# Transformer-style block: gated LRU and pooling mixer, gated FFN, embedding gate

A Trainium2 kernel in Tile, and a series of changes to it. Each change is traced through the code, then its result is given.

The kernel keeps activations transposed, as [128, 1024] tiles, and runs the large products either directly, mostly with `plain()`, or as seven Strassen-Winograd products with `strassen()`. Each fp32 operand of these products is split into a rounded part by `hi` on the Scalar engine and a remainder by `lo` on the Vector engine (v2 by `split_scaled`, on the same two engines), and `mm3` or `mm6` adds three of the four partial products in PSUM. `drive()` walks a list of units: for each one it issues the previous unit's `post`, loads weights ahead, calls `second()` and `first()` on coming weight operands, runs `pre` and background generators, and then emits the matmuls. Nearly all SBUF tiles share the 51 slots of tag "a", PSUM has eight one-bank tiles, and several intermediates go through DRAM. Semaphores come from tracked reads and writes in code order, so what the author must get right is the code order of in-place overwrites such as S3 over A11 or T1 over B11.

## The kernel

This version passes the check below.

~~~python
from collections import deque
from contextlib import ExitStack
import concourse.bass as bass
import concourse.tile as tile
from concourse import mybir
from concourse._compat import with_exitstack
F32 = mybir.dt.float32
BF16 = mybir.dt.bfloat16
F32R = mybir.dt.float32r
AF = mybir.ActivationFunctionType
ALU = mybir.AluOpType
ET = mybir.EngineType
P = 128
D = 1024
T = 1024
H = 512
KD = D // P
DFF = 2816
NJ = DFF // P
PLE = 256
KP = PLE // P
NG = 4
NH = 8
EPS = 1e-6
LRU_C = 8.0
NA = 51
NWARM = 10
NFIRST = 4
NHOLD = 4
CHUNKS = ((0, 3), (3, 7), (7, 11))
AHEAD = 3
LOADS = 2
RATE = 0.5
C_G1, C_BG, C_PS, C_CW, C_CB, C_BR, C_BI, C_LAM, C_G2, C_G3, C_GF = (
    0, 8, 24, 28, 60, 68, 76, 84, 92, 100, 108)
NCONST = 116
PRODUCT = {1: ("A11", "B11", "A"), 2: ("A12", "B21", "B"), 3: ("S4", "B22", "C"),
           4: ("A22", "T4", "A"), 5: ("S1", "T1", "C"), 6: ("S2", "T2", "A"), 7: ("S3", "T3", "A")}
class Unit:
    def __init__(self, wops, emit, post=None, pre=None, us=2.7):
        self.wops, self.emit, self.post, self.pre, self.us = wops, emit, post, pre, us
        self.ahead, self.loads = AHEAD, LOADS
        self.early = None
@with_exitstack
def hybrid_block(ctx: ExitStack, tc: tile.TileContext, xT, pT, vec, w_in, w_rgig, w_pool,
                 w_pproj, w_lru, w_out, w_fin, w_fout, w_pg, w_pp, outT):
    nc = tc.nc
    act, dve, pool, pe = nc.scalar, nc.vector, nc.gpsimd, nc.tensor
    cp = ctx.enter_context(tc.tile_pool(name="cp", bufs=1))
    ap_ = ctx.enter_context(tc.tile_pool(name="ap", bufs=1))
    dp = ctx.enter_context(tc.tile_pool(name="dp", bufs=1, space=bass.MemoryType.DRAM))
    pp = ctx.enter_context(tc.tile_pool(name="pp", bufs=8, space=bass.MemoryType.PSUM))
    ctx.enter_context(tc.manual_schedule(engines={ET.PE, ET.SP, ET.DVE, ET.Activation, ET.Pool}))
    def at(name, dt=F32):
        return ap_.tile([P, T], dt, name=name, tag="a", bufs=NA)
    def ps():
        return pp.tile([P, H], F32, name="ps", tag="ps")
    def spill(name):
        return dp.tile([P, T], F32, name=name, tag=name)
    LOW, HIGH = slice(0, H), slice(H, T)
    def store(out, x):
        pool.dma_start(out, x)
    warm = cp.tile([P, H], BF16, name="warm")
    dve.memset(warm, 1.0)
    wps = ps()
    for _ in range(NWARM):
        pe.matmul(wps, warm[:, :P], warm, start=True, stop=True)
    cv = cp.tile([P, NCONST], F32, name="cv")
    mean = cp.tile([P, 1], F32, name="mean")
    pool.memset(mean, 1.0 / D)
    ident = cp.tile([P, P], F32, name="ident")
    pool.memset(ident, 1.0)
    pool.affine_select(ident, ident, pattern=[[-1, P]], compare_op=ALU.is_equal, fill=0.0, base=0,
                       channel_multiplier=1)
    icnt = cp.tile([P, 16], F32, name="icnt")
    for t in range(16):
        pool.memset(icnt[:, t:t + 1], 1.0 / (t + 1))
    def col(base, i):
        return cv[:, base + i:base + i + 1]
    def hi(op, x):
        act.copy(op[:, :x.shape[1]], x)
    def lo(op, x):
        n = x.shape[1]
        dve.tensor_tensor(op[:, H:H + n], x, op[:, :n].bitcast(F32), ALU.subtract)
    def split(x, name):
        ops = at(name, F32R), at(name, F32R)
        for op, s in zip(ops, (LOW, HIGH)):
            hi(op, x[:, s])
        for op, s in zip(ops, (LOW, HIGH)):
            lo(op, x[:, s])
        return ops
    def split_scaled(x, scale, name):
        ops = at(name, F32R), at(name, F32R)
        for op, s in zip(ops, (LOW, HIGH)):
            act.activation(op[:, :H], x[:, s], AF.Copy, scale=scale)
        for op, s in zip(ops, (LOW, HIGH)):
            dve.scalar_tensor_tensor(op[:, H:], x[:, s], scale, op[:, :H].bitcast(F32), ALU.mult,
                                     ALU.subtract)
        return ops
    class Raw:
        def __init__(self, src):
            self.src, self.tile = src, None
        def load(self):
            if self.tile is None:
                n = self.src.shape[-1]
                self.tile = at("wr")
                nc.sync.dma_start(self.tile[:, :n], self.src)
    class Direct:
        def __init__(self, raw, a, b):
            self.raw, self.a, self.b = raw, a, b
        def load(self):
            self.raw.load()
        def first(self):
            self.x = self.raw.tile[:, self.a:self.b]
            self.op = at("w", F32R)
            hi(self.op, self.x)
        def second(self):
            lo(self.op, self.x)
            del self.x
    class PairOf:
        def __init__(self, src1, src2, shared, j):
            self.r1, self.r2 = Raw(src1), Raw(src2)
            self.shared, self.j = shared, j
            self.n = src1.shape[-1] // 2
        def place(self, name):
            n = self.n
            if name == "S2":
                t = self.shared[self.j // 2]
                return t[:, :n] if self.j % 2 == 0 else t[:, H:H + n]
            r, right = {"A11": (self.r1, 0), "S3": (self.r1, 0), "A12": (self.r1, 1), "S4": (self.r1, 1),
                        "A21": (self.r2, 0), "S1": (self.r2, 0), "A22": (self.r2, 1)}[name]
            return r.tile[:, right * n:(right + 1) * n]
        def operand(self, name):
            if name == "S2" and self.j // 2 not in self.shared:
                self.shared[self.j // 2] = at("s2")
            for f, out, a, b in {"S1": ((dve.tensor_sub, "S3", "A11", "A21"),
                                        (dve.tensor_add, "S1", "A21", "A22")),
                                 "S2": ((dve.tensor_sub, "S2", "A22", "S3"),),
                                 "S4": ((dve.tensor_sub, "S4", "A12", "S2"),)}.get(name, ()):
                f(self.place(out), self.place(a), self.place(b))
            return at("w", F32R), self.place(name)
    class Sum:
        def __init__(self, pair, name):
            self.pair, self.name = pair, name
        def load(self):
            if self.name in ("A11", "A12"):
                self.pair.r1.load()
            else:
                self.pair.r2.load()
        def first(self):
            self.op, self.x = self.pair.operand(self.name)
            hi(self.op, self.x)
        def second(self):
            lo(self.op, self.x)
            del self.x
    def mm3(bank, wop, c, xop, first, last, more=False):
        a, b = wop[:, c * P:(c + 1) * P], wop[:, H + c * P:H + (c + 1) * P]
        pe.matmul(bank, a, xop[:, :H], start=first, stop=False, skip_group_check=more)
        pe.matmul(bank, a, xop[:, H:], start=False, stop=False, skip_group_check=more)
        pe.matmul(bank, b, xop[:, :H], start=False, stop=last, skip_group_check=more)
    def mm6(banks, wop, c, xops, first, last):
        a, b = wop[:, c * P:(c + 1) * P], wop[:, H + c * P:H + (c + 1) * P]
        for w, s, f, e in ((a, LOW, first, False), (a, HIGH, False, False), (b, LOW, False, last)):
            for bank, xop in zip(banks, xops):
                pe.matmul(bank, w, xop[:, s], start=f, stop=e)
    background = deque()
    have = set()
    credit = [0.0]
    def step(g):
        try:
            return next(g)
        except StopIteration:
            background.remove(g)
            return 0.0
    def run_background(us):
        credit[0] = min(credit[0] + us, 3.0)
        waiting = []
        while credit[0] > 0:
            g = next((g for g in list(background)[:2] if g not in waiting), None)
            if g is None:
                return
            cost = step(g)
            if cost is None:
                waiting.append(g)
            else:
                credit[0] -= cost
                if g in background and len(background) > 1 and background[0] is g:
                    background[0], background[1] = background[1], background[0]
    def force(*keys):
        while any(k not in have for k in keys):
            assert background or inserted, keys
            for g in list(background)[:2]:
                step(g)
            while inserted:
                u = inserted.popleft()
                u.emit()
                u.post()
    def finish(g):
        for _ in g:
            pass
    units = []
    inserted = deque()
    def drive():
        wseq, place = [], {}
        for u in units:
            for w in u.wops:
                if id(w) not in place:
                    place[id(w)] = len(wseq)
                    wseq.append(w)
        loaded = made = done = 0
        at_w = -1
        before = None
        def after():
            if before is not None and before.post is not None:
                before.post()
        for u in units:
            while inserted:
                after()
                before = inserted.popleft()
                before.emit()
            after()
            before = u
            if u.early is not None:
                u.early()
            for w in u.wops:
                at_w = max(at_w, place[id(w)])
            last = min(at_w + u.ahead, len(wseq) - 1)
            while loaded < len(wseq) and loaded <= last + 1 + u.loads:
                wseq[loaded].load()
                loaded += 1
            while done < made and done <= last:
                wseq[done].second()
                done += 1
            while made < len(wseq) and made <= last + 1:
                wseq[made].first()
                made += 1
            while done <= at_w:
                wseq[done].second()
                done += 1
            if u.pre is not None:
                u.pre()
            run_background(u.us * RATE)
            u.emit()
        after()
    def add_square(x, ss, first):
        if first:
            act.activation(ss, x, AF.Square)
        else:
            sq = at("sq")
            act.activation(sq, x, AF.Square)
            dve.tensor_add(ss, ss, sq)
    class Rstd:
        def __init__(self, ss, t0=0, t1=T):
            self.ss, self.t0, self.t1, self.n = ss, t0, t1, (t1 - t0) // P
        def sums(self, last=None):
            n = self.n
            m = ps()
            for i in range(n):
                t = self.t0 + i * P
                pe.matmul(m[:, i:i + 1], self.ss[:, t:t + P], mean, start=True, stop=last is None)
                if last is not None:
                    pe.matmul(m[:, i:i + 1], last[:, i * P:(i + 1) * P], mean, start=False, stop=True)
            sm = cp.tile([P, 3, 8], F32, name="sm", tag="sm", bufs=3)
            v, r, t = (sm[:, i, :n] for i in range(3))
            dve.tensor_scalar(v, m[:, :n], EPS, None, ALU.add)
            act.activation(t, v, AF.Sqrt)
            dve.reciprocal(r, t)
            dve.tensor_mul(t, r, r)
            dve.tensor_mul(t, t, v)
            dve.tensor_scalar(t, t, -0.5, 1.5, ALU.mult, ALU.add)
            dve.tensor_mul(r, r, t)
            self.v, self.r = v, r
        def spread(self, r=None, keep=True):
            r = self.r if r is None else r
            rep = at("rstd") if keep else None
            for b in range(0, self.n, 4):
                bank = ps()
                n = min(4, self.n - b)
                for i in range(n):
                    pe.matmul(bank[:, i * P:(i + 1) * P],
                              r[:, b + i:b + i + 1].broadcast_to([P, P]), ident, start=True, stop=True)
                if not keep:
                    return bank
                act.copy(rep[:, self.t0 + b * P:self.t0 + (b + n) * P], bank[:, :n * P])
            return rep
    class Acts:
        def __init__(self, nk=4):
            self.op, self.a, self.b, self.done, self.nk = {}, {}, {}, set(), nk
            self.steps = [(n, k, s) for n in ORDER for k, s in
                          [(0, 0)] + [p for k in range(1, nk) for p in ((k, 0), (k - 1, 1))] + [(nk - 1, 1)]]
        def source(self, name, k):
            t = (self.b if name in ("B21", "B22") else self.a)[k]
            return t[:, HIGH if name in ("B22", "T3") else LOW]
        def run(self, name, k, second):
            if (name, k, second) in self.done:
                return
            self.done.add((name, k, second))
            x = self.source(name, k)
            if second:
                lo(self.op[name, k], x)
                return
            a = self.a[k]
            if name == "T1":
                dve.tensor_sub(x, a[:, HIGH], x)
            elif name == "T2":
                b = self.b[k]
                dve.tensor_sub(x, b[:, HIGH], x)
                dve.tensor_sub(a[:, HIGH], b[:, HIGH], a[:, HIGH])
            elif name == "T4":
                dve.tensor_sub(x, self.b[k][:, LOW], x)
            self.op[name, k] = at("x" + name, F32R)
            hi(self.op[name, k], x)
        def make(self, name, part=1.0):
            mine = [s for s in self.steps if s[0] == name]
            for s in mine[:-int(-len(mine) * part // 1)]:
                self.run(*s)
    ORDER = ("B11", "T1", "T2", "B21", "T3", "B22", "T4")
    QS = (1, 5, 6, 2, 7, 3, 4)
    def strassen(acts, pairs, out_of, pre=None, nk=4, last=None, groups=None):
        ws = []
        banks = {}
        outs = {}
        n = len(pairs)
        groups = groups or [3] + [2] * ((n - 6) // 2) + [3]
        for size in groups:
            shared = {}
            ws += [PairOf(*p, shared, j) for j, p in enumerate(pairs[len(ws):len(ws) + size])]
        def unit(i, q, where, j, size):
            wname, xname, bname = PRODUCT[q]
            w = Sum(ws[i], wname)
            def emit():
                if (i, bname) not in banks:
                    banks[i, bname] = ps()
                bank = banks[i, bname]
                first = q in (1, 2, 5)
                for k in range(nk):
                    mm3(bank, w.op, k, acts.op[xname, k], first and k == 0, k == nk - 1,
                        not first)
            def post():
                if i not in outs:
                    outs[i] = out_of(i)
                outs[i](q, banks[i, bname])
            u = Unit([w], emit, post, us=0.68 * nk)
            if pre is not None and where == 0:
                u.pre = lambda: pre(q, j, size)
            elif last is not None and where == len(groups) - 1:
                u.pre = lambda: last(q, j, size)
            return u
        i = 0
        for where, size in enumerate(groups):
            units.extend(unit(i + j, q, where, j, size) for q in QS for j in range(size))
            i += size
    def some_operands(acts, k, names):
        for name in names:
            if name == "T2":
                acts.run("T1", k, 0)
                acts.run("T1", k, 1)
            acts.run(name, k, 0)
            yield {"T1": 0.7, "T2": 1.4, "T4": 0.7}.get(name, 0.1)
            yield None
            acts.run(name, k, 1)
            yield 0.7
    def prepare(acts):
        def pre(q, j, size):
            at_q = QS.index(q)
            if j == 0:
                acts.make(ORDER[at_q])
            if at_q + 1 < len(ORDER):
                acts.make(ORDER[at_q + 1], part=(j + 1) / size)
        return pre
    class Plain:
        def __init__(self, then1, then2):
            self.then = then1, then2
            self.z, self.left = None, {2, 3}
        def __call__(self, q, bank):
            if self.z is None:
                self.z = at("z"), at("z")
            self.left.discard(q)
            z1, z2 = self.z
            if q == 1:
                act.copy(z1[:, LOW], bank)
            elif q == 2:
                dve.tensor_add(z1[:, LOW], z1[:, LOW], bank)
            elif q == 6:
                act.copy(z1[:, HIGH], bank)
            elif q == 3:
                dve.tensor_add(z1[:, HIGH], z1[:, HIGH], bank)
            elif q == 5:
                act.copy(z2[:, HIGH], bank)
            elif q == 7:
                dve.tensor_add(z2[:, HIGH], z2[:, HIGH], bank)
            else:
                act.copy(z2[:, LOW], bank)
                self.then[1](z2)
            if q in (2, 3) and not self.left:
                self.then[0](z1)
    ps_raw = [at("pr") for _ in range(KP)]
    xk = [at("x") for _ in range(KD)]
    wpp_ops = [Direct(Raw(w_pp[m]), 0, PLE) for m in range(KD)]
    act.dma_start(cv, vec)
    for k in range(KD):
        nc.sync.dma_start(xk[k], xT[k])
    for k in range(KP):
        nc.sync.dma_start(ps_raw[k], pT[k])
        wpp_ops[k].load()
    for k in range(KP, KD):
        wpp_ops[k].load()
    ss1 = at("ss")
    for k in range(KD):
        add_square(xk[k], ss1, k == 0)
    pops = [(at("p", F32R), at("p", F32R)) for _ in ps_raw]
    for k in range(KP):
        for i in (0, 1):
            for f in (hi, lo):
                f(pops[k][i], ps_raw[k][:, (LOW, HIGH)[i]])
        wpp_ops[k].first()
        wpp_ops[k].second()
    for w in wpp_ops[KP:]:
        w.first()
        w.second()
    e_spill = [spill(f"e{m}") for m in range(KD)]
    norm1 = Rstd(ss1)
    state = {}
    def ple_unit(m):
        banks = []
        w = wpp_ops[m]
        def emit():
            if m == 0:
                norm1.sums()
            banks.extend((ps(), ps()))
            for k in range(KP):
                if k == 1 and m == 2:
                    state["rstd1"] = norm1.spread()
                for bank, xop in zip(banks, pops[k]):
                    mm3(bank, w.op, k, xop, k == 0, k == KP - 1)
        def post():
            e = at("e")
            act.copy(e[:, LOW], banks[0])
            act.copy(e[:, HIGH], banks[1])
            store(e_spill[m], e)
        u = Unit([], emit, post)
        if m < 2:
            u.ahead, u.loads = -2, 6
        else:
            u.ahead = min(2 * m - 4, AHEAD)
        return u
    beside = [ple_unit(m) for m in range(NFIRST, KD)]
    for m in range(NFIRST):
        units.append(ple_unit(m))
    xa = Acts()
    def normed(x, g):
        dve.scalar_tensor_tensor(x, x, g, state["rstd1"], ALU.mult, ALU.mult)
    prepare_x = prepare(xa)
    def pre_z(q, j, size):
        if q == 1 and j:
            for k in (2 * j - 2, 2 * j - 1):
                normed(xk[4 + k], col(C_G1, 4 + k))
                xa.b[k] = xk[4 + k]
        prepare_x(q, j, size)
        if q == 4:
            have.add("xa")
    sc = cp.tile([P, 8, NH], F32, name="sc")
    e_, d_, s_, s2, acc, mx, nsp, psp = (sc[:, i, :] for i in range(8))
    def softplus():
        while "xa" not in have:
            yield None
        lam = cv[:, C_LAM:C_LAM + NH]
        act.activation(e_, lam, AF.Abs)
        act.activation(e_, e_, AF.Exp, scale=-1.0)
        pool.tensor_scalar(d_, e_, 2.0, None, ALU.add)
        yield None
        dve.reciprocal(d_, d_)
        pool.tensor_mul(s_, e_, d_)
        pool.tensor_mul(s2, s_, s_)
        pool.tensor_scalar(acc, s2, 1.0 / 17, 1.0 / 15, ALU.mult, ALU.add)
        for q in (13, 11, 9, 7, 5, 3, 1):
            pool.tensor_mul(acc, acc, s2)
            pool.tensor_scalar(acc, acc, 1.0 / q, None, ALU.add)
        pool.tensor_mul(acc, acc, s_)
        pool.tensor_scalar(mx, lam, -1.0, 0.0, ALU.mult, ALU.max)
        pool.tensor_add(acc, acc, acc)
        pool.tensor_add(acc, acc, mx)
        pool.tensor_scalar(nsp, acc, -LRU_C, None, ALU.mult)
        pool.tensor_scalar(psp, acc, LRU_C, None, ALU.mult)
        yield 0.4
    def kept_operands(a, b, out, k, key):
        acts = Acts(1)
        acts.a[0], acts.b[0] = a, b
        for name in ORDER:
            acts.run(name, 0, 0)
            yield {"T1": 0.7, "T2": 1.4, "T4": 0.7}.get(name, 0.1)
            yield None
            acts.run(name, 0, 1)
            store(out[name, k], acts.op.pop((name, 0)).bitcast(F32))
            yield 0.7
        have.add((key, k))
    class Loaded:
        def __init__(self, src, key, k0, n, order, begin, step):
            self.src, self.key, self.k0, self.op = src, key, k0, {}
            self.order, self.begin, self.step, self.units = order, begin, step, 0
        def load_some(self, every=False):
            n = len(self.order) if every else int((self.units - self.begin) / self.step) + 1
            self.units += 1
            for name, k in self.order[len(self.op):max(n, 0)]:
                force((self.key, self.k0 + k))
                self.op[name, k] = at("l" + name, F32R)
                nc.sync.dma_start(self.op[name, k].bitcast(F32), self.src[name, self.k0 + k])
    gl_spill = [spill(f"gl{c}") for c in range(NH)]
    y_spill = [spill(f"y{c}") for c in range(NH)]
    g_spill = [spill(f"g{i}") for i in range(16)]
    m_spill = [spill(f"mx{i}") for i in range(NG)]
    def chain(c, z):
        while "xa" not in have:
            yield None
        if c % 2:
            for _ in range(5):
                yield None
        xc = at("xc")
        act.activation(xc, z, AF.Identity, scale=col(C_CW, 3 * NH + c), bias=col(C_CB, c))
        yield None
        for j in (2, 1, 0):
            d = 3 - j
            dve.scalar_tensor_tensor(xc[:, d:], z[:, :T - d], col(C_CW, j * NH + c), xc[:, d:],
                                     ALU.mult, ALU.add)
            if j == 2:
                wr = at("wrg")[:, :2 * P]
                nc.sync.dma_start(wr, w_rgig[c])
            yield 1.3
        w = at("wrgo", F32R)
        xo = {0: at("xc0", F32R)}
        hi(w, wr)
        hi(xo[0], xc[:, LOW])
        yield None
        lo(w, wr)
        lo(xo[0], xc[:, LOW])
        yield 1.1
        r, ig = at("r"), at("ig")
        def half(h):
            banks = []
            def emit():
                banks.extend((ps(), ps()))
                for i in (0, 1):
                    mm3(banks[i], w, i, xo[h], True, True)
            def post():
                s = (LOW, HIGH)[h]
                act.activation(r[:, s], banks[0], AF.Sigmoid, bias=col(C_BR, c))
                act.activation(ig[:, s], banks[1], AF.Sigmoid, bias=col(C_BI, c))
                have.add(("rg", c, h))
            return Unit([], emit, post)
        yield None
        inserted.append(half(0))
        xo[1] = at("xc1", F32R)
        hi(xo[1], xc[:, HIGH])
        yield None
        lo(xo[1], xc[:, HIGH])
        yield 0.7
        yield None
        inserted.append(half(1))
        while ("rg", c, 1) not in have:
            yield None
        th, q = at("th"), at("q")
        act.activation(th, r, AF.Tanh, scale=psp[:, c:c + 1])
        act.activation(r, r, AF.Exp, scale=nsp[:, c:c + 1])
        act.activation(q, r, AF.Square)
        dve.tensor_mul(ig, ig, xc)
        yield 1.2
        yield None
        dve.scalar_tensor_tensor(th, q, 1.0, th, ALU.add, ALU.mult)
        dve.tensor_scalar(th, th, 0.0, None, ALU.max)
        yield 1.9
        act.activation(th, th, AF.Sqrt)
        pool.memset(th[:, 0:1], 1.0)
        while ("gl", c) not in have:
            yield None
        gl = at("gl")
        nc.sync.dma_start(gl, gl_spill[c])
        yield None
        dve.tensor_mul(ig, ig, th)
        yield 1.2
        dve.tensor_tensor_scan(ig, r, ig, 0.0, ALU.mult, ALU.add)
        yield 2.3
        dve.tensor_mul(ig, ig, gl)
        yield 1.2
        store(y_spill[c], ig)
        have.add(("y", c))
    wpo = {}
    def pooling(gi, z):
        while "xa" not in have:
            yield None
        w = 2 << gi
        cur = z
        for i in range(gi + 1):
            d = 1 << i
            nxt = at("ws")
            pool.tensor_copy(nxt[:, :d], cur[:, :d])
            dve.tensor_add(nxt[:, d:], cur[:, d:], cur[:, :T - d])
            cur = nxt
            yield 1.3
        wr = at("wrp")[:, :P]
        nc.sync.dma_start(wr, w_pool[:, gi * P:(gi + 1) * P])
        dve.tensor_mul(cur[:, :w], cur[:, :w], icnt[:, :w])
        dve.tensor_sub(cur[:, :w], cur[:, :w], z[:, :w])
        dve.scalar_tensor_tensor(cur[:, w:], cur[:, w:], 1.0 / w, z[:, w:], ALU.mult, ALU.subtract)
        yield 1.6
        wo = at("wpo", F32R)
        xo = {0: at("pl0", F32R)}
        hi(wo, wr)
        hi(xo[0], cur[:, LOW])
        yield None
        lo(wo, wr)
        lo(xo[0], cur[:, LOW])
        yield 0.9
        mx_ = at("mx")
        def half(h):
            bank = []
            def emit():
                bank.append(ps())
                mm3(bank[0], wo, 0, xo[h], True, True)
            def post():
                act.activation(mx_[:, (LOW, HIGH)[h]], bank[0], AF.Copy, scale=col(C_PS, gi))
                if h == 1:
                    store(m_spill[gi], mx_)
                    have.add(("mx", gi))
            return Unit([], emit, post)
        yield None
        inserted.append(half(0))
        xo[1] = at("pl1", F32R)
        hi(xo[1], cur[:, HIGH])
        yield None
        lo(xo[1], cur[:, HIGH])
        yield 0.7
        yield None
        inserted.append(half(1))
        yield 0.1
    ZP, ZL, ZG, ZS = 0, 4, 12, 20
    def then(i):
        def lru(z):
            background.append(chain(i - ZL, z))
            if i == ZL + NH - 1:
                background.append(begin_mixed())
        def pool_(z):
            background.append(pooling(i, z))
        def gelu(z):
            act.activation(z, z, AF.Gelu_apprx_tanh)
            store(gl_spill[i - ZG], z)
            have.add(("gl", i - ZG))
        def gate(z):
            act.activation(z, z, AF.Sigmoid, bias=col(C_BG, i - ZS))
            store(g_spill[i - ZS], z)
        return gate if i >= ZS else gelu if i >= ZG else lru if i >= ZL else pool_
    zs = []
    rest = [(ZS + i, ZS + i + 1) for i in range(0, 16, 2)]
    rest[1:1] = [(ZP, ZP + 1)]
    rest[3:3] = [(ZP + 2, ZP + 3)]
    for c in range(0, NH, 2):
        zs += [(ZL + c, ZL + c + 1), (ZG + c, ZG + c + 1)] + rest[:2]
        rest = rest[2:]
    zs += rest
    background.append(softplus())
    def last_z(q, j, size):
        if q == 6:
            have.add("free")
    strassen(xa, [(w_in[a], w_in[b]) for a, b in zs],
             lambda i: Plain(then(zs[i][0]), then(zs[i][1])), pre_z, last=last_z)
    def early():
        for k in range(4):
            normed(xk[k], col(C_G1, k))
            xa.a[k] = xk[k]
            xa.run("B11", k, 0)
            if k:
                xa.run("B11", k - 1, 1)
        xa.run("B11", 3, 1)
    units[NFIRST].early = early
    for i, u in enumerate(beside):
        units.insert(NFIRST + 1 + 2 * i, u)
    def plain(srcs, nk, xs_of, done, pre=None, side=1, order=None):
        order = order or range(nk)
        mine = {}
        for m, src in enumerate(srcs):
            raws = Raw(src)
            banks = {}
            parts = [(a, min(a + 4, nk)) for a in range(0, nk, 4)]
            for a, b in parts:
                w = Direct(raws, a * P, b * P)
                def emit(m=m, w=w, a=a, b=b, banks=banks):
                    if a == 0:
                        banks[m] = ps(), ps()
                    xs = xs_of()
                    for k in order[a:b]:
                        mm6(banks[m], w.op, k % 4, xs[k], k == order[0], k == order[-1])
                def post(m=m, b=b, banks=banks):
                    if b == nk:
                        done(m, banks[m])
                def before(m=m, a=a):
                    if pre is not None:
                        pre(m, a)
                mine[m, a] = Unit([w], emit, post, before, us=1.36 * (b - a))
        seq = [(m, a) for a, b in parts for m in range(side)]
        seq += [(m, a) for m in range(side, len(srcs)) for a, b in parts]
        units.extend(mine[i] for i in seq)
    mixed, ys = {}, {}
    t0 = {}
    gate_of = {}
    def load_gate(i):
        gate_of[i] = at("g")
        nc.sync.dma_start(gate_of[i], g_spill[i])
    def reload(src, into, key, name):
        x = at(name)
        nc.sync.dma_start(x, src)
        yield None
        yield None
        ops = into[key] = at(name, F32R), at(name, F32R)
        hi(ops[0], x[:, LOW])
        hi(ops[1], x[:, HIGH])
        yield None
        lo(ops[0], x[:, LOW])
        lo(ops[1], x[:, HIGH])
        have.add((name, "op", key))
        yield 1.4
    def begin_mixed():
        while "free" not in have or any(("mx", g) not in have for g in range(NG)):
            yield None
        for gi in range(NG):
            background.append(reload(m_spill[gi], mixed, gi, "mx"))
        load_gate(0)
    def pre_pproj(m, a):
        if m == 0:
            force(*[("y", c) for c in range(NH)], *[("mx", "op", g) for g in range(NG)])
            for c in range(NH):
                background.append(reload(y_spill[c], ys, c, "y"))
        if m + 1 < KD:
            load_gate(m + 1)
    def done_pproj(m, banks):
        g = gate_of.pop(m)
        for b, s in zip(banks, (LOW, HIGH)):
            dve.tensor_mul(g[:, s], g[:, s], b)
        t0[m] = g
    plain([w_pproj[m] for m in range(KD)], NG, lambda: mixed, done_pproj, pre_pproj)
    ma = Acts()
    def pre_lru(m, a):
        if m == 0 and a == 0:
            force(*[("y", "op", c) for c in range(4)])
            load_gate(8)
        if m == 0 and a == 4:
            force(*[("y", "op", c) for c in range(4, NH)])
        if a == 0 and m + 1 < KD:
            load_gate(8 + m + 1)
    def done_lru(m, banks):
        g = gate_of.pop(8 + m)
        for b, s in zip(banks, (LOW, HIGH)):
            dve.tensor_mul(g[:, s], g[:, s], b)
        dve.tensor_add(g, g, t0.pop(m))
        if m % 2 == 0:
            ma.a[m // 2] = g
            background.append(some_operands(ma, m // 2, ("B11", "T1")))
        else:
            ma.b[m // 2] = g
            background.append(some_operands(ma, m // 2, ("T2", "B21")))
    plain([w_lru[m] for m in range(KD)], KD, lambda: ys, done_lru, pre_lru, 2)
    h_spill = [spill(f"h{m}") for m in range(KD)]
    va = Acts()
    xr = {}
    def load_xr(m):
        xr[m] = at("xr")
        nc.sync.dma_start(xr[m], xT[m])
    prepare_m = prepare(ma)
    def loads_of_group(m0):
        def pre(q, j, size):
            i = QS.index(q)
            if m0 == 0:
                if i == 0 and j == 0:
                    state["ss2"] = at("ss")
                    state["rep1"] = norm1.spread()
                prepare_m(q, j, size)
            if j == 0 and i in (2, 3, 4, 5):
                load_xr(m0 + {2: 0, 3: 2, 4: 1, 5: 3}[i])
        return pre
    def residual(m):
        def then(z):
            h = xr.pop(m)
            dve.tensor_add(h, h, z)
            store(h_spill[m], h)
            v = at("v")
            dve.scalar_tensor_tensor(v, h, col(C_G2, m), state["rep1"], ALU.mult, ALU.mult)
            if m % 2 == 0:
                va.a[m // 2] = v
                background.append(some_operands(va, m // 2, ("B11", "T1")))
            else:
                va.b[m // 2] = v
                background.append(some_operands(va, m // 2, ("T2",)))
            add_square(h, state["ss2"], m == 0)
            if m == KD - 1:
                state["norm2"] = Rstd(state["ss2"])
        return then
    strassen(ma, [(w_out[2 * i], w_out[2 * i + 1]) for i in range(KD // 2)],
             lambda i: Plain(residual(2 * i), residual(2 * i + 1)), loads_of_group(0),
             last=loads_of_group(4), groups=[2, 2])
    f_spill = [spill(f"f{j}") for j in range(NJ)]
    prepare_v = prepare(va)
    def pre_fin(q, j, size):
        prepare_v(q, j, size)
        if q == 5 and j == 0:
            state["norm2"].sums()
            n2 = state["norm2"]
            ratio = cp.tile([P, 8], F32, name="ratio")
            dve.reciprocal(ratio, norm1.r)
            dve.tensor_mul(ratio, ratio, n2.r)
            state["ratio"] = ratio
        if q == 7 and j == 0:
            state["rep2"] = state["norm2"].spread(state["ratio"])
        if q == 4:
            have.add("va")
    class Gated:
        def __init__(self, j):
            self.j, self.g, self.u, self.left = j, None, None, 7
        def __call__(self, q, bank):
            if self.g is None:
                self.g, self.u = at("fg"), at("fu")
            g, u = self.g, self.u
            if q == 1:
                act.copy(g[:, LOW], bank)
            elif q == 2:
                dve.tensor_add(g[:, LOW], g[:, LOW], bank)
            elif q == 6:
                act.copy(g[:, HIGH], bank)
            elif q == 3:
                dve.tensor_add(g[:, HIGH], g[:, HIGH], bank)
            elif q == 5:
                act.copy(u[:, HIGH], bank)
            elif q == 7:
                dve.tensor_add(u[:, HIGH], u[:, HIGH], bank)
            else:
                dve.tensor_mul(u[:, LOW], bank, state["rep2"][:, LOW])
            self.left -= 1
            if not self.left:
                background.append(self.last())
        def last(self):
            while "va" not in have:
                yield None
            rep, g, u = state["rep2"], self.g, self.u
            dve.tensor_mul(g, g, rep)
            act.activation(g, g, AF.Silu)
            dve.tensor_mul(u[:, HIGH], u[:, HIGH], rep[:, HIGH])
            yield 1.9
            yield None
            dve.tensor_mul(u, u, g)
            f_tile[self.j] = u
            yield 1.2
            if self.j % 2:
                k = self.j // 2
                background.append(kept_operands(f_tile.pop(2 * k), f_tile.pop(2 * k + 1), f_spill, k, "f"))
    f_tile = {}
    f_spill = {(n, k): dp.tile([P, T], F32, name=f"f{n}_{k}", tag=f"f{n}_{k}")
               for n in ORDER for k in range(NJ // 2)}
    hs, v2 = {}, {}
    class Residual:
        def __init__(self, c, i):
            self.c, self.i, self.left = c, i, [4, 3]
            if c == 0:
                for m in (2 * i, 2 * i + 1):
                    hs[m] = at("h")
            elif c == 1:
                self.h = at("hr"), at("hr")
                for m, h in zip((2 * i, 2 * i + 1), self.h):
                    nc.sync.dma_start(h, h_spill[m])
        def __call__(self, q, bank):
            h = hs[2 * self.i], hs[2 * self.i + 1]
            for t, s in {1: ((0, LOW),), 2: ((0, LOW),), 6: ((0, HIGH),), 3: ((0, HIGH),),
                         5: ((1, HIGH),), 7: ((1, HIGH),), 4: ((1, LOW),)}[q]:
                if self.c == 0 and q in (1, 5, 6, 4):
                    act.copy(h[t][:, s], bank)
                else:
                    dve.tensor_add(h[t][:, s], h[t][:, s], bank)
                self.left[t] -= 1
                if not self.left[t] and self.c == 1:
                    dve.tensor_add(h[t], h[t], self.h[t])
                if not self.left[t] and self.c == len(CHUNKS) - 1:
                    complete.append(2 * self.i + t)
                    if "room" in have:
                        some_v2()
    complete = deque()
    def some_v2():
        while complete:
            done_fout(complete.popleft())
    def done_fout(m):
        if "ss3" not in state:
            state["ss3"] = at("ss")
            first = True
        else:
            first = False
        v2[m] = split_scaled(hs[m], col(C_G3, m), "v2")
        add_square(hs[m], state["ss3"], first)
    chunks = [Loaded(f_spill, "f", k0, k1 - k0, [(n, k) for n in ORDER for k in range(k1 - k0)],
                     4 if k0 == 0 else 3, 1.1 if k0 == 0 else 0.8) for k0, k1 in CHUNKS]
    def next_chunk(c):
        def last(q, j, size):
            if c < len(CHUNKS):
                chunks[c].load_some()
                return
            if q == QS[3]:
                have.add("room")
            if "room" in have and complete:
                done_fout(complete.popleft())
        return last
    strassen(va, [(w_fin[j], w_fin[NJ + j]) for j in range(NJ)], Gated, pre_fin,
             last=next_chunk(0))
    for c, (k0, k1) in enumerate(CHUNKS):
        def pre_fout(q, j, size, c=c):
            chunks[c].load_some()
        strassen(chunks[c], [(w_fout[2 * i, :, k0 * 2 * P:k1 * 2 * P],
                              w_fout[2 * i + 1, :, k0 * 2 * P:k1 * 2 * P]) for i in range(KD // 2)],
                 lambda i, c=c: Residual(c, i), pre_fout, k1 - k0, next_chunk(c + 1), [2, 2])
    def run_all():
        while background:
            for g in list(background)[:2]:
                step(g)
    es = {}
    def load_e(m):
        es[m] = at("e")
        nc.sync.dma_start(es[m], e_spill[m])
    def ple_gate(m, s, bank, ss, last=False):
        hm = hs[m][:, s]
        g = state["gp"] = at("pg")
        g = g[:, :H]
        dve.tensor_mul(g, bank, state["rstd3"][:, s])
        act.activation(g, g, AF.Sigmoid)
        some()
        dve.tensor_mul(g, g, es[m][:, s])
        dve.tensor_add(hm, hm, g)
        if m == 0:
            act.activation(ss[:, s], hm, AF.Square)
        else:
            sq = at("sq")[:, :H]
            act.activation(sq, hm, AF.Square)
            some()
            if last:
                return sq
            dve.tensor_add(ss[:, s], ss[:, s], sq)
    def put_out(rstd4, m, s):
        hm = hs[m][:, s]
        dve.scalar_tensor_tensor(hm, hm, col(C_GF, m), rstd4, ALU.mult, ALU.mult)
        nc.sync.dma_start(outT[m, :, s], hm)
    todo = deque()
    def some():
        if todo:
            put_out(*todo.popleft())
    def pre_pg(m, a):
        if m == 0 and a == 0:
            run_all()
            state["ss4"] = at("ss4")
            load_e(0)
            load_e(1)
        elif a == 0 and m + 1 < KD:
            load_e(m + 1)
        if m == 0 and a == 4:
            state["norm3"] = Rstd(state["ss3"])
            state["norm3"].sums()
    def done_pg(m, banks):
        if "rstd3" not in state:
            state["rstd3"] = state["norm3"].spread()
        for b, s in zip(banks, (LOW, HIGH)):
            ple_gate(m, s, b, state["ss4"])
    plain([w_pg[m] for m in range(KD - NHOLD)], KD, lambda: v2, done_pg, pre_pg, 3,
          (0, 1, 2, 3, 4, 6, 5, 7))
    tails = {}
    for m in range(KD - NHOLD, KD):
        r = Raw(w_pg[m])
        tails[m] = Direct(r, 0, H), Direct(r, H, T)
    halves = {}
    for p, s in enumerate((LOW, HIGH)):
        for m in range(KD - NHOLD, KD):
            bank = []
            def emit(p=p, m=m, bank=bank):
                bank.append(ps())
                for k in range(KD):
                    if p == 1 and m == KD - NHOLD and k == 5:
                        halves[0] = Rstd(state["ss4"], 0, H)
                        halves[0].sums()
                    mm3(bank[0], tails[m][k // 4].op, k % 4, v2[k][p], k == 0, k == KD - 1)
                if p == 1 and m == KD - NHOLD:
                    rep = halves[0].spread(keep=False)
                    todo.extend((rep, i, LOW) for i in range(KD))
            def post(p=p, m=m, s=s, bank=bank):
                end = p == 1 and m == KD - 1
                sq = ple_gate(m, s, bank[0], state["ss4"], end)
                if not end:
                    some()
                    return
                while todo:
                    some()
                n4 = Rstd(state["ss4"], H, T)
                n4.sums(sq)
                rep = n4.spread(keep=False)
                for i in range(KD):
                    put_out(rep, i, HIGH)
            def pre(p=p, m=m):
                if p == 0 and m + 1 < KD:
                    load_e(m + 1)
            units.append(Unit(list(tails[m]), emit, post, pre, us=5.4))
    drive()
def kernel(**inputs):
    import numpy as np
    import concourse.bacc as bacc
    from concourse.bass_utils import run_bass_kernel_spmd
    a = {k: np.asarray(v) for k, v in inputs.items()}
    def cols(v):
        return v.reshape(-1, P).T
    def tiles(w):
        k, m = w.shape
        return np.ascontiguousarray(
            w.reshape(k // P, P, m // P, P).transpose(2, 1, 0, 3)).reshape(m // P, P, k)
    vec = np.concatenate([
        cols(a["norm1_g"][0]), cols(a["b_gate"][0].reshape(-1)), cols(a["pool_scale"][0]),
        cols(a["conv_w"][0].reshape(-1)), cols(a["conv_b"][0]), cols(a["b_rg"][0].reshape(-1)),
        cols(a["b_ig"][0].reshape(-1)), cols(a["lru_lambda"][0]), cols(a["norm2_g"][0]),
        cols(a["ple_norm_g"][0]), cols(a["final_g"])], axis=1)
    def pairs(w):
        return w.reshape(KD // 2, 2, P, -1).transpose(1, 0, 2, 3).reshape(D, -1)
    blocks = [2 * k + i for k0, k1 in CHUNKS for i in (0, 1) for k in range(k0, k1)]
    arrays = {
        "xT": a["x"][0].T.reshape(KD, P, T),
        "pT": a["p"][0, 0].T.reshape(KP, P, T),
        "vec": vec,
        "w_in": tiles(a["w_in"][0]),
        "w_rgig": np.concatenate([a["w_rg"][0], a["w_ig"][0]], axis=2),
        "w_pool": a["pool_w"][0].transpose(1, 0, 2).reshape(P, NG * P),
        "w_pproj": tiles(a["pool_proj"][0]),
        "w_lru": tiles(a["lru_proj"][0]),
        "w_out": tiles(pairs(a["w_out"][0])),
        "w_fin": tiles(pairs(a["w_ffn_in"][0])),
        "w_fout": tiles(a["w_ffn_out"][0].reshape(NJ, P, D)[blocks].reshape(DFF, D)),
        "w_pg": tiles(a["w_ple_gate"][0]),
        "w_pp": tiles(a["w_ple_proj"][0]),
    }
    arrays = {k: np.ascontiguousarray(v) for k, v in arrays.items()}
    nc = bacc.Bacc("TRN2", target_bir_lowering=False, num_devices=1)
    args = [nc.dram_tensor(k, v.shape, F32, kind="ExternalInput").ap() for k, v in arrays.items()]
    args.append(nc.dram_tensor("outT", (KD, P, T), F32, kind="ExternalOutput").ap())
    with tile.TileContext(nc) as tc:
        hybrid_block(tc, *args)
    r = run_bass_kernel_spmd(nc, [arrays], core_ids=[0])
    got = np.asarray(r.results[0]["outT"])
    return np.ascontiguousarray(got.reshape(D, T).T).reshape(1, T, D)
~~~

## The check

Each version is built for the chip and then run in the instruction-level simulator with its race detector on. The run must end, and the outputs must be finite and agree with the reference within bounds. A version can fail by a data race (a PSUM bank conflict among them), a semaphore race, a deadlock, NaN or inf, wrong values, a read of memory that it has not written, or a refusal by the build. The simulator fills memory that was never written with NaN and refuses most reads of bytes that still belong to an earlier tile. Tile gives a tile its slot at its first write; tiles of one tag take their slots in the order in which the code first writes them, while other ready work may be reordered; a deadlock over slots is found when the kernel is built.

## Change 1, to the kernel above

~~~diff
--- before.py
+++ after.py
@@ -25,7 +25,6 @@
 LRU_C = 8.0
 NA = 51
 NWARM = 10
-NFIRST = 4
 NHOLD = 4
 CHUNKS = ((0, 3), (3, 7), (7, 11))
 AHEAD = 3
@@ -40,7 +39,6 @@
     def __init__(self, wops, emit, post=None, pre=None, us=2.7):
         self.wops, self.emit, self.post, self.pre, self.us = wops, emit, post, pre, us
         self.ahead, self.loads = AHEAD, LOADS
-        self.early = None
 @with_exitstack
 def hybrid_block(ctx: ExitStack, tc: tile.TileContext, xT, pT, vec, w_in, w_rgig, w_pool,
                  w_pproj, w_lru, w_out, w_fin, w_fout, w_pg, w_pp, outT):
@@ -220,8 +218,6 @@
                 before.emit()
             after()
             before = u
-            if u.early is not None:
-                u.early()
             for w in u.wops:
                 at_w = max(at_w, place[id(w)])
             last = min(at_w + u.ahead, len(wseq) - 1)
@@ -398,38 +394,38 @@
     xk = [at("x") for _ in range(KD)]
     wpp_ops = [Direct(Raw(w_pp[m]), 0, PLE) for m in range(KD)]
     act.dma_start(cv, vec)
-    for k in range(KD):
-        nc.sync.dma_start(xk[k], xT[k])
     for k in range(KP):
-        nc.sync.dma_start(ps_raw[k], pT[k])
+        nc.sync.dma_start(ps_raw[k][:, LOW], pT[k][:, LOW])
+        nc.sync.dma_start(ps_raw[k][:, HIGH], pT[k][:, HIGH])
         wpp_ops[k].load()
     for k in range(KP, KD):
         wpp_ops[k].load()
-    ss1 = at("ss")
     for k in range(KD):
-        add_square(xk[k], ss1, k == 0)
+        nc.sync.dma_start(xk[k], xT[k])
+    e_spill = [spill(f"e{m}") for m in range(KD)]
     pops = [(at("p", F32R), at("p", F32R)) for _ in ps_raw]
-    for k in range(KP):
-        for i in (0, 1):
+    for i in (0, 1):
+        for k in range(KP):
             for f in (hi, lo):
                 f(pops[k][i], ps_raw[k][:, (LOW, HIGH)[i]])
-        wpp_ops[k].first()
-        wpp_ops[k].second()
+            if i == 0:
+                wpp_ops[k].first()
+                wpp_ops[k].second()
     for w in wpp_ops[KP:]:
         w.first()
         w.second()
-    e_spill = [spill(f"e{m}") for m in range(KD)]
+    ss1 = at("ss")
     norm1 = Rstd(ss1)
     state = {}
     def ple_unit(m):
         banks = []
         w = wpp_ops[m]
         def emit():
-            if m == 0:
-                norm1.sums()
             banks.extend((ps(), ps()))
             for k in range(KP):
-                if k == 1 and m == 2:
+                if k == 1 and m == 5:
+                    norm1.sums()
+                if k == 1 and m == 7:
                     state["rstd1"] = norm1.spread()
                 for bank, xop in zip(banks, pops[k]):
                     mm3(bank, w.op, k, xop, k == 0, k == KP - 1)
@@ -438,20 +434,30 @@
             act.copy(e[:, LOW], banks[0])
             act.copy(e[:, HIGH], banks[1])
             store(e_spill[m], e)
-        u = Unit([], emit, post)
-        if m < 2:
-            u.ahead, u.loads = -2, 6
+        def pre():
+            if 1 <= m <= KD // 2:
+                for k in (2 * m - 2, 2 * m - 1):
+                    add_square(xk[k], ss1, k == 0)
+        u = Unit([], emit, post, pre)
+        if m < 6:
+            u.ahead, u.loads = -2, 7
         else:
-            u.ahead = min(2 * m - 4, AHEAD)
+            u.ahead = 2 * m - 11
         return u
-    beside = [ple_unit(m) for m in range(NFIRST, KD)]
-    for m in range(NFIRST):
+    for m in range(KD):
         units.append(ple_unit(m))
     xa = Acts()
     def normed(x, g):
         dve.scalar_tensor_tensor(x, x, g, state["rstd1"], ALU.mult, ALU.mult)
     prepare_x = prepare(xa)
     def pre_z(q, j, size):
+        if q == 1 and j == 0:
+            for k in range(4):
+                normed(xk[k], col(C_G1, k))
+                xa.a[k] = xk[k]
+                xa.run("B11", k, 0)
+                if k:
+                    xa.run("B11", k - 1, 1)
         if q == 1 and j:
             for k in (2 * j - 2, 2 * j - 1):
                 normed(xk[4 + k], col(C_G1, 4 + k))
@@ -662,17 +668,6 @@
             have.add("free")
     strassen(xa, [(w_in[a], w_in[b]) for a, b in zs],
              lambda i: Plain(then(zs[i][0]), then(zs[i][1])), pre_z, last=last_z)
-    def early():
-        for k in range(4):
-            normed(xk[k], col(C_G1, k))
-            xa.a[k] = xk[k]
-            xa.run("B11", k, 0)
-            if k:
-                xa.run("B11", k - 1, 1)
-        xa.run("B11", 3, 1)
-    units[NFIRST].early = early
-    for i, u in enumerate(beside):
-        units.insert(NFIRST + 1 + 2 * i, u)
     def plain(srcs, nk, xs_of, done, pre=None, side=1, order=None):
         order = order or range(nk)
         mine = {}
~~~

The change loads pT and w_pp before xT, runs all PLE units ahead of the first w_in product, and moves the squares, norm1 and the first B11 operands later. Two things are to be checked: whether ss1 holds the squares of all eight xk tiles when norm1.sums() reads it, and whether both halves of every B11 operand are written before the first product reads them.

`pre()` of PLE unit m calls `add_square` for `k in (2 * m - 2, 2 * m - 1)` when `1 <= m <= KD // 2`, so units 1 to 4 cover k = 0 to 7, two each. The k == 0 call writes ss1 with AF.Square and the other seven add to it. `norm1.sums()` stands in emit of unit 5, so all eight writes precede it in code, and its matmuls wait on the last tracked add. `norm1.spread()` follows in unit 7, before `normed` first uses `state["rstd1"]`.

`pre_z` at q == 1, j == 0 issues `xa.run("B11", k, 0)` for k = 0 to 3 and the second halves for k = 0 to 2. `prepare_x` then calls `acts.make(ORDER[at_q])` with part 1.0, whose eight steps leave only (3, 1) to run. T1, which overwrites the LOW columns of `a[k]` that B11 is read from, is made after that, and emit comes after pre.

The weight ramp also holds: unit 6 makes first(0) and first(1), and unit 7 calls second(0) and second(1) before first(3) writes S3 over A11 of pair 0.

Verdict: it passes the check.

Result: the version passed the check.

## Change 2, on top of change 1

~~~diff
--- before.py
+++ after.py
@@ -206,7 +206,7 @@
                     place[id(w)] = len(wseq)
                     wseq.append(w)
         loaded = made = done = 0
-        at_w = -1
+        at_w = 0
         before = None
         def after():
             if before is not None and before.post is not None:
@@ -310,8 +310,8 @@
             mine = [s for s in self.steps if s[0] == name]
             for s in mine[:-int(-len(mine) * part // 1)]:
                 self.run(*s)
-    ORDER = ("B11", "T1", "T2", "B21", "T3", "B22", "T4")
-    QS = (1, 5, 6, 2, 7, 3, 4)
+    ORDER = ("B11", "T1", "T2", "B21", "B22", "T3", "T4")
+    QS = (1, 5, 6, 2, 3, 7, 4)
     def strassen(acts, pairs, out_of, pre=None, nk=4, last=None, groups=None):
         ws = []
         banks = {}
@@ -348,9 +348,6 @@
             i += size
     def some_operands(acts, k, names):
         for name in names:
-            if name == "T2":
-                acts.run("T1", k, 0)
-                acts.run("T1", k, 1)
             acts.run(name, k, 0)
             yield {"T1": 0.7, "T2": 1.4, "T4": 0.7}.get(name, 0.1)
             yield None
@@ -439,10 +436,7 @@
                 for k in (2 * m - 2, 2 * m - 1):
                     add_square(xk[k], ss1, k == 0)
         u = Unit([], emit, post, pre)
-        if m < 6:
-            u.ahead, u.loads = -2, 7
-        else:
-            u.ahead = 2 * m - 11
+        u.ahead = -1 if m < 5 else 3 * m - 15
         return u
     for m in range(KD):
         units.append(ple_unit(m))
@@ -533,13 +527,16 @@
                 nc.sync.dma_start(wr, w_rgig[c])
             yield 1.3
         w = at("wrgo", F32R)
-        xo = {0: at("xc0", F32R)}
+        xo = at("xc0", F32R), at("xc1", F32R)
         hi(w, wr)
         hi(xo[0], xc[:, LOW])
+        hi(xo[1], xc[:, HIGH])
         yield None
         lo(w, wr)
         lo(xo[0], xc[:, LOW])
         yield 1.1
+        lo(xo[1], xc[:, HIGH])
+        yield 0.7
         r, ig = at("r"), at("ig")
         def half(h):
             banks = []
@@ -555,11 +552,6 @@
             return Unit([], emit, post)
         yield None
         inserted.append(half(0))
-        xo[1] = at("xc1", F32R)
-        hi(xo[1], xc[:, HIGH])
-        yield None
-        lo(xo[1], xc[:, HIGH])
-        yield 0.7
         yield None
         inserted.append(half(1))
         while ("rg", c, 1) not in have:
@@ -609,34 +601,27 @@
         dve.scalar_tensor_tensor(cur[:, w:], cur[:, w:], 1.0 / w, z[:, w:], ALU.mult, ALU.subtract)
         yield 1.6
         wo = at("wpo", F32R)
-        xo = {0: at("pl0", F32R)}
+        xo = at("pl0", F32R), at("pl1", F32R)
         hi(wo, wr)
         hi(xo[0], cur[:, LOW])
+        hi(xo[1], cur[:, HIGH])
         yield None
         lo(wo, wr)
         lo(xo[0], cur[:, LOW])
-        yield 0.9
+        lo(xo[1], cur[:, HIGH])
+        yield 1.6
+        banks = []
         mx_ = at("mx")
-        def half(h):
-            bank = []
-            def emit():
-                bank.append(ps())
-                mm3(bank[0], wo, 0, xo[h], True, True)
-            def post():
-                act.activation(mx_[:, (LOW, HIGH)[h]], bank[0], AF.Copy, scale=col(C_PS, gi))
-                if h == 1:
-                    store(m_spill[gi], mx_)
-                    have.add(("mx", gi))
-            return Unit([], emit, post)
-        yield None
-        inserted.append(half(0))
-        xo[1] = at("pl1", F32R)
-        hi(xo[1], cur[:, HIGH])
-        yield None
-        lo(xo[1], cur[:, HIGH])
-        yield 0.7
-        yield None
-        inserted.append(half(1))
+        def emit():
+            banks.extend((ps(), ps()))
+            mm6(banks, wo, 0, xo, True, True)
+        def post():
+            for b, s in zip(banks, (LOW, HIGH)):
+                act.activation(mx_[:, s], b, AF.Copy, scale=col(C_PS, gi))
+            store(m_spill[gi], mx_)
+            have.add(("mx", gi))
+        yield None
+        inserted.append(Unit([], emit, post))
         yield 0.1
     ZP, ZL, ZG, ZS = 0, 4, 12, 20
     def then(i):
@@ -747,10 +732,9 @@
         dve.tensor_add(g, g, t0.pop(m))
         if m % 2 == 0:
             ma.a[m // 2] = g
-            background.append(some_operands(ma, m // 2, ("B11", "T1")))
         else:
             ma.b[m // 2] = g
-            background.append(some_operands(ma, m // 2, ("T2", "B21")))
+            background.append(some_operands(ma, m // 2, ORDER[:4]))
     plain([w_lru[m] for m in range(KD)], KD, lambda: ys, done_lru, pre_lru, 2)
     h_spill = [spill(f"h{m}") for m in range(KD)]
     va = Acts()
@@ -779,11 +763,15 @@
             dve.scalar_tensor_tensor(v, h, col(C_G2, m), state["rep1"], ALU.mult, ALU.mult)
             if m % 2 == 0:
                 va.a[m // 2] = v
-                background.append(some_operands(va, m // 2, ("B11", "T1")))
+                if m // 2 >= 2:
+                    va.run("B11", m // 2, 0)
             else:
                 va.b[m // 2] = v
-                background.append(some_operands(va, m // 2, ("T2",)))
+                if m // 2 < 2:
+                    background.append(some_operands(va, m // 2, ORDER[:3]))
             add_square(h, state["ss2"], m == 0)
+            if m // 2 >= 2:
+                va.run("B11", m // 2, 1)
             if m == KD - 1:
                 state["norm2"] = Rstd(state["ss2"])
         return then
~~~

The change swaps B22 and T3 in ORDER and QS, starts at_w at 0 with a new ramp, and regroups the work of chain, pooling and some_operands. Two things are to be checked: whether T1 is complete for a given k before T2 overwrites its source, and whether second() has read A12 before S4 is written over it.

T1 for a given k lies in `a[k][:, LOW]`, its `lo` reads those columns, and `run("T2", k, 0)` overwrites them. `some_operands` issues both halves of one name before the next, and `ORDER[:4]` and `ORDER[:3]` both put T1 before T2. In `prepare`, T2 steps start at q = 5, after `acts.make(ORDER[at_q])` has run all eight T1 steps; `done` makes repeated calls return. T2 leaves T3 in `a[:, HIGH]`, and B22 only reads `b`, so their swap disturbs neither.

With `at_w = 0`, PLE unit 0 issues first(0) and second(0). Unit 5 issues first(1); unit 6, with last = 3, issues second(1), then first(2) to first(4); unit 7, with last = 6, issues second(2) to second(4), then first(5) to first(7). Each A11 split at 0, 1, 2 thus precedes S1 at 3, 4, 5.

From index 8 on, product unit p calls second(p + 3) before first(p + 4). A12 of a pair stands `size` places, 3 or 2, before its S4, so its remainder is read first. Bank A still receives products 1, 6, 7, 4 in that order.

Verdict: it passes the check.

Result: the version passed the check.

## Change 3, to the kernel above

~~~diff
--- before.py
+++ after.py
@@ -717,6 +717,15 @@
         lo(ops[1], x[:, HIGH])
         have.add((name, "op", key))
         yield 1.4
+    ya = Acts()
+    def reload_pair(k):
+        t = at("y"), at("y")
+        for i in (0, 1):
+            nc.sync.dma_start(t[i], y_spill[2 * k + i])
+        yield None
+        yield None
+        ya.a[k], ya.b[k] = t
+        yield from some_operands(ya, k, ORDER[:5])
     def begin_mixed():
         while "free" not in have or any(("mx", g) not in have for g in range(NG)):
             yield None
@@ -736,7 +745,7 @@
             dve.tensor_mul(g[:, s], g[:, s], b)
         t0[m] = g
     plain([w_pproj[m] for m in range(KD)], NG, lambda: mixed, done_pproj, pre_pproj)
-    ma = Acts()
+    ms = {}
     def pre_lru(m, a):
         if m == 0 and a == 0:
             force(*[("y", "op", c) for c in range(4)])
@@ -750,12 +759,7 @@
         for b, s in zip(banks, (LOW, HIGH)):
             dve.tensor_mul(g[:, s], g[:, s], b)
         dve.tensor_add(g, g, t0.pop(m))
-        if m % 2 == 0:
-            ma.a[m // 2] = g
-            background.append(some_operands(ma, m // 2, ("B11", "T1")))
-        else:
-            ma.b[m // 2] = g
-            background.append(some_operands(ma, m // 2, ("T2", "B21")))
+        ms[m] = split(g, "m")
     plain([w_lru[m] for m in range(KD)], KD, lambda: ys, done_lru, pre_lru, 2)
     h_spill = [spill(f"h{m}") for m in range(KD)]
     va = Acts()
@@ -763,22 +767,19 @@
     def load_xr(m):
         xr[m] = at("xr")
         nc.sync.dma_start(xr[m], xT[m])
-    prepare_m = prepare(ma)
-    def loads_of_group(m0):
-        def pre(q, j, size):
-            i = QS.index(q)
-            if m0 == 0:
-                if i == 0 and j == 0:
-                    state["ss2"] = at("ss")
-                    state["rep1"] = norm1.spread()
-                prepare_m(q, j, size)
-            if j == 0 and i in (2, 3, 4, 5):
-                load_xr(m0 + {2: 0, 3: 2, 4: 1, 5: 3}[i])
-        return pre
+    def pre_out(m, a):
+        if a == 0:
+            if m == 0:
+                state["ss2"] = at("ss")
+                state["rep1"] = norm1.spread()
+                load_xr(0)
+            if m + 1 < KD:
+                load_xr(m + 1)
     def residual(m):
         def then(z):
             h = xr.pop(m)
-            dve.tensor_add(h, h, z)
+            for b, s in zip(z, (LOW, HIGH)):
+                dve.tensor_add(h[:, s], h[:, s], b)
             store(h_spill[m], h)
             v = at("v")
             dve.scalar_tensor_tensor(v, h, col(C_G2, m), state["rep1"], ALU.mult, ALU.mult)
@@ -792,9 +793,7 @@
             if m == KD - 1:
                 state["norm2"] = Rstd(state["ss2"])
         return then
-    strassen(ma, [(w_out[2 * i], w_out[2 * i + 1]) for i in range(KD // 2)],
-             lambda i: Plain(residual(2 * i), residual(2 * i + 1)), loads_of_group(0),
-             last=loads_of_group(4), groups=[2, 2])
+    plain([w_out[m] for m in range(KD)], KD, lambda: ms, lambda m, banks: residual(m)(banks), pre_out, 2)
     f_spill = [spill(f"f{j}") for j in range(NJ)]
     prepare_v = prepare(va)
     def pre_fin(q, j, size):
@@ -1026,7 +1025,7 @@
         "w_pool": a["pool_w"][0].transpose(1, 0, 2).reshape(P, NG * P),
         "w_pproj": tiles(a["pool_proj"][0]),
         "w_lru": tiles(a["lru_proj"][0]),
-        "w_out": tiles(pairs(a["w_out"][0])),
+        "w_out": tiles(a["w_out"][0]),
         "w_fin": tiles(pairs(a["w_ffn_in"][0])),
         "w_fout": tiles(a["w_ffn_out"][0].reshape(NJ, P, D)[blocks].reshape(DFF, D)),
         "w_pg": tiles(a["w_ple_gate"][0]),
~~~

The change computes the w_out product with plain() on split operands in ms instead of strassen() on ma, and adds an unused reload_pair. Two things are to be checked: whether the NA slots of tag "a" cover ms together with the v tiles, their operands and the weights, and whether the row order of w_out matches the index of ms.

ms holds 8 × 2 = 16 tiles until w_out's last output tile. The fullest point of w_out in code order is unit (7, 0): 16 ms, ss2 and rep1, `xr[7]`, seven v tiles, B11, T1 and T2 for k = 0 to 2 with B11 for k = 3 (10), five raw w_fin tiles (three r1, two r2) and five split weights. That is 16 + 2 + 1 + 7 + 10 + 5 + 5 = 46. When `ms[6]` is split in w_lru, 16 ys, 14 ms, two gates, one t0, two raw tiles and four split weights make 39. Both stay within NA = 51, so no write there waits on a release that stands later in the code.

`tiles(a["w_out"][0])` puts rows kP to kP + 127 in columns kP to kP + 127 of each tile. `Direct(raws, a * P, b * P)` takes four such blocks, and `mm6` pairs block `k % 4` with `xs[k]`. `ms[m]` comes from output tile m of w_lru, whose columns are not permuted, so `ms[k]` is feature block k and meets rows k. The even-odd `pairs` order belonged to `ma`, which no remaining line reads.

Verdict: it passes the check.

Result: the version passed the check.

## Change 4, on top of change 3

~~~diff
--- before.py
+++ after.py
@@ -439,10 +439,10 @@
             act.copy(e[:, HIGH], banks[1])
             store(e_spill[m], e)
         u = Unit([], emit, post)
-        if m < 2:
+        if m < 3:
             u.ahead, u.loads = -2, 6
         else:
-            u.ahead = min(2 * m - 4, AHEAD)
+            u.ahead = min(2 * m - 6, AHEAD)
         return u
     beside = [ple_unit(m) for m in range(NFIRST, KD)]
     for m in range(NFIRST):
@@ -717,15 +717,6 @@
         lo(ops[1], x[:, HIGH])
         have.add((name, "op", key))
         yield 1.4
-    ya = Acts()
-    def reload_pair(k):
-        t = at("y"), at("y")
-        for i in (0, 1):
-            nc.sync.dma_start(t[i], y_spill[2 * k + i])
-        yield None
-        yield None
-        ya.a[k], ya.b[k] = t
-        yield from some_operands(ya, k, ORDER[:5])
     def begin_mixed():
         while "free" not in have or any(("mx", g) not in have for g in range(NG)):
             yield None
~~~

The change holds back weight preparation by one more PLE unit, lowers the later ahead values, and deletes ya and reload_pair. Two things are to be checked: whether second() of each A11 operand has read its source before operand("S1") writes S3 over it, and whether nothing that remains refers to ya or reload_pair.

PLE units 0 to 2 have ahead -2 with `at_w` = -1, so last is -3 and no operand is made. Unit 3 has ahead 0 and last -1, so `made <= last + 1` admits only first(0). The next unit, `units[4]`, is the first w_in product: `at_w` = 0, ahead 3, last = 3. Its second() loop stops at `done < made` after second(0), because made is 1. The first() loop then issues first(1), first(2), first(3) and first(4).

Group one has three pairs, so indices 0 to 2 are A11 and 3 to 5 are S1. first(4) calls `operand("S1")` on pair 1, which writes S3 = A11 - A21 into the left half of `r1`, where A11 lies. second(1) is issued only in the following PLE unit, where last is 2. Its `lo` computes S3 minus the rounded A11, so the two parts sum to A11 - A21. Tracked order keeps this free of a race, but product 1 of pair 1 is wrong, and bank A carries it into z1 and z2.

`reload_pair` was called by no line and only it used `ya`, so that deletion is harmless.

Verdict: it gives wrong values.

Result: the version gave wrong values.

~~~text
output 0 (1, 1024, 1024): relative error 4.214e-01 (under 2e-2 is asked for); farthest at (0, 432, 986): -4.946200370788574 for 2.2873001098632812
~~~

## Change 5, on top of change 3

~~~diff
--- before.py
+++ after.py
@@ -735,32 +735,44 @@
     def pre_pproj(m, a):
         if m == 0:
             force(*[("y", c) for c in range(NH)], *[("mx", "op", g) for g in range(NG)])
-            for c in range(NH):
-                background.append(reload(y_spill[c], ys, c, "y"))
+            for k in range(NH // 2):
+                background.append(reload_pair(k))
         if m + 1 < KD:
             load_gate(m + 1)
     def done_pproj(m, banks):
         g = gate_of.pop(m)
         for b, s in zip(banks, (LOW, HIGH)):
             dve.tensor_mul(g[:, s], g[:, s], b)
-        t0[m] = g
+        store(t_spill[m], g)
+    t_spill = [spill(f"t{m}") for m in range(KD)]
     plain([w_pproj[m] for m in range(KD)], NG, lambda: mixed, done_pproj, pre_pproj)
     ms = {}
-    def pre_lru(m, a):
-        if m == 0 and a == 0:
-            force(*[("y", "op", c) for c in range(4)])
-            load_gate(8)
-        if m == 0 and a == 4:
-            force(*[("y", "op", c) for c in range(4, NH)])
-        if a == 0 and m + 1 < KD:
-            load_gate(8 + m + 1)
-    def done_lru(m, banks):
-        g = gate_of.pop(8 + m)
-        for b, s in zip(banks, (LOW, HIGH)):
-            dve.tensor_mul(g[:, s], g[:, s], b)
-        dve.tensor_add(g, g, t0.pop(m))
-        ms[m] = split(g, "m")
-    plain([w_lru[m] for m in range(KD)], KD, lambda: ys, done_lru, pre_lru, 2)
+    prepare_y = prepare(ya)
+    def gates_of_group(m0):
+        def pre(q, j, size):
+            i = QS.index(q)
+            if m0 == 0:
+                if i == 0 and j == 0:
+                    while len(ya.b) < NH // 2:
+                        for g in list(background)[:2]:
+                            step(g)
+                prepare_y(q, j, size)
+            if j == 0 and i in (2, 3, 4, 5):
+                m = m0 + {2: 0, 3: 2, 4: 1, 5: 3}[i]
+                load_gate(8 + m)
+                t0[m] = at("t")
+                nc.sync.dma_start(t0[m], t_spill[m])
+        return pre
+    def merge(m):
+        def then(z):
+            g = gate_of.pop(8 + m)
+            dve.tensor_mul(g, g, z)
+            dve.tensor_add(g, g, t0.pop(m))
+            ms[m] = split(g, "m")
+        return then
+    strassen(ya, [(w_lru[2 * i], w_lru[2 * i + 1]) for i in range(KD // 2)],
+             lambda i: Plain(merge(2 * i), merge(2 * i + 1)), gates_of_group(0),
+             last=gates_of_group(4), groups=[2, 2])
     h_spill = [spill(f"h{m}") for m in range(KD)]
     va = Acts()
     xr = {}
@@ -793,7 +805,8 @@
             if m == KD - 1:
                 state["norm2"] = Rstd(state["ss2"])
         return then
-    plain([w_out[m] for m in range(KD)], KD, lambda: ms, lambda m, banks: residual(m)(banks), pre_out, 2)
+    plain([w_out[m] for m in range(KD)], KD, lambda: ms, lambda m, banks: residual(m)(banks), pre_out, 2,
+          (0, 1, 2, 3, 4, 6, 5, 7))
     f_spill = [spill(f"f{j}") for j in range(NJ)]
     prepare_v = prepare(va)
     def pre_fin(q, j, size):
~~~

The change computes the w_lru product with strassen() on reloaded y pairs, spills the gated pooling result to t_spill, and reorders the k loop for w_out. Two things are to be checked: whether ya.a and ya.b are filled for every k before prepare_y uses them, and whether the row blocks of w_lru follow the order in which y_spill is divided between ya.a and ya.b.

`pre_pproj` at m == 0 forces every y and appends `reload_pair(k)` for k = 0 to 3. Each generator sets `ya.a[k], ya.b[k] = t` together. At the first w_lru unit, `gates_of_group(0)` loops on `while len(ya.b) < NH // 2`, stepping the background until four entries exist, and only then calls `prepare_y`. Both dictionaries are full when `prepare_y` uses them, so this place holds.

`reload_pair` loads `y_spill[2 * k + i]`, so `ya.a` holds y blocks 0, 2, 4, 6 and `ya.b` holds 1, 3, 5, 7. `PairOf` halves each 1024-column w_lru tile at n = 512. The array is `tiles(a["lru_proj"][0])`, in natural row order, so the left half (A11, A21) holds row blocks 0 to 3 and the right half (A12, A22) holds 4 to 7. `mm3` pairs column block k of a half with operand k.

The seven products therefore sum W0·y0, W1·y2, W2·y4, W3·y6, W4·y1, W5·y3, W6·y5 and W7·y7. Only the first and last match, and six of eight blocks multiply the wrong rows. `merge` gates that sum into every `ms[m]`, so all later values are wrong.

Verdict: it gives wrong values.

Result: the version gave wrong values.

~~~text
output 0 (1, 1024, 1024): relative error 1.253e+00 (under 2e-2 is asked for); farthest at (0, 222, 484): -6.13725471496582 for 13.214729309082031
~~~

## Change 6, on top of change 3

~~~diff
--- before.py
+++ after.py
@@ -232,6 +232,9 @@
                 wseq[done].second()
                 done += 1
             while made < len(wseq) and made <= last + 1:
+                if made - done >= 2:
+                    wseq[done].second()
+                    done += 1
                 wseq[made].first()
                 made += 1
             while done <= at_w:
@@ -429,7 +432,7 @@
                 norm1.sums()
             banks.extend((ps(), ps()))
             for k in range(KP):
-                if k == 1 and m == 2:
+                if k == 1 and m == 1:
                     state["rstd1"] = norm1.spread()
                 for bank, xop in zip(banks, pops[k]):
                     mm3(bank, w.op, k, xop, k == 0, k == KP - 1)
@@ -717,15 +720,6 @@
         lo(ops[1], x[:, HIGH])
         have.add((name, "op", key))
         yield 1.4
-    ya = Acts()
-    def reload_pair(k):
-        t = at("y"), at("y")
-        for i in (0, 1):
-            nc.sync.dma_start(t[i], y_spill[2 * k + i])
-        yield None
-        yield None
-        ya.a[k], ya.b[k] = t
-        yield from some_operands(ya, k, ORDER[:5])
     def begin_mixed():
         while "free" not in have or any(("mx", g) not in have for g in range(NG)):
             yield None
~~~

The change makes drive() call second() on the oldest operand when two are pending, moves norm1.spread() to the second PLE unit, and deletes ya and reload_pair. Two things are to be checked: whether norm1.r is written before spread() reads it at m == 1, and whether every second() reads its source before a later first() overwrites it.

`norm1.sums()` is issued at the start of emit for m == 0 and sets `self.r` after its last `dve.tensor_mul(r, r, t)`. ss1 is already complete, because the loop over `add_square(xk[k], ss1, k == 0)` stands before `drive()`. The spread at m == 1 is issued one unit later, so its matmuls read r behind a tracked write. Its first consumer is `early` on `units[4]`, three units on.

Index i of wseq is overwritten only by its own pair's later operand: S1 puts S3 over A11 `size` places later, and S4 goes over A12 at 2 × `size` places. With `size` 2 or 3 the shortest distance is 2. The new lines call `wseq[done].second()` whenever `made - done >= 2`, so before first(i) every second() through i - 2 has been issued, which covers that distance.

In the ramp, unit 2 issues first(0); unit 3 issues second(0), first(1), first(2); `units[4]` issues second(1), second(2), first(3), first(4). A11 of pairs 0 and 1 is read before S3 replaces it. No remaining line uses `ya` or `reload_pair`.

Verdict: it passes the check.

Result: the version passed the check.

## Change 7, on top of change 6

~~~diff
--- before.py
+++ after.py
@@ -232,9 +232,6 @@
                 wseq[done].second()
                 done += 1
             while made < len(wseq) and made <= last + 1:
-                if made - done >= 2:
-                    wseq[done].second()
-                    done += 1
                 wseq[made].first()
                 made += 1
             while done <= at_w:
@@ -432,7 +429,7 @@
                 norm1.sums()
             banks.extend((ps(), ps()))
             for k in range(KP):
-                if k == 1 and m == 1:
+                if k == 1 and m == 2:
                     state["rstd1"] = norm1.spread()
                 for bank, xop in zip(banks, pops[k]):
                     mm3(bank, w.op, k, xop, k == 0, k == KP - 1)
@@ -787,7 +784,8 @@
             if m == KD - 1:
                 state["norm2"] = Rstd(state["ss2"])
         return then
-    plain([w_out[m] for m in range(KD)], KD, lambda: ms, lambda m, banks: residual(m)(banks), pre_out, 2)
+    plain([w_out[m] for m in range(KD)], KD, lambda: ms, lambda m, banks: residual(m)(banks), pre_out, 2,
+          (0, 1, 2, 3, 4, 6, 5, 7))
     f_spill = [spill(f"f{j}") for j in range(NJ)]
     prepare_v = prepare(va)
     def pre_fin(q, j, size):
~~~

The change removes the pending-operand rule from drive(), returns norm1.spread() to m == 2, and gives the w_out product the k order 0, 1, 2, 3, 4, 6, 5, 7. Two things are to be checked: whether second() of each A11 operand precedes the write of S3 over its source, and whether each k in order pairs its ms entry with the matching block of w.op.

PLE unit 2 has ahead 0 and `at_w` = -1, so it issues first(0). Unit 3 has ahead 2 and last 1: it issues second(0), then first(1) and first(2). `units[4]`, the first product, has last = 3: second(1) and second(2), then first(3) and first(4). Indices 0 to 2 are A11 and 3 to 5 are S1, so all three A11 remainders are read before the first S3 is written. Afterwards product unit p calls second(p + 3) before first(p + 4), a lag of one, and later groups separate A11 from S1 by 2 or 3 places. `norm1.spread()` at unit 2 still precedes `early` on `units[4]`.

In `plain`, part a = 0 walks `order[0:4]` = 0, 1, 2, 3 and part a = 4 walks `order[4:8]` = 4, 6, 5, 7. The second `Direct` holds blocks 4 to 7, and `k % 4` gives 0, 2, 1, 3, so block k meets `xs[k]`. start is set only for k == 0 and stop only for k == 7. By the Trainium skill's PSUM page, a later matmul without the first flag adds where the bit is set, so each bank sums all eight blocks.

Verdict: it passes the check.

Result: the version passed the check.
